# A change to a kernel

A Trainium2 kernel in raw Bass. Each change is traced through the code before it is run; then its result is given, and at the end why.

## The inputs

From the reference program:

~~~python
D_MODEL = 1024
BATCH = 1
SEQ = 256
DEPTH = 2
MEM_TOKENS = 256
GRID_W = 64
A_HEADS = 4
A_HEAD_DIM = D_MODEL // 8
A_WIDTH = A_HEADS * A_HEAD_DIM
A_CONV = 5
A_CHUNK = 128
B_HEADS = 8
B_HEAD_DIM = D_MODEL // 16
B_WIDTH = B_HEADS * B_HEAD_DIM
NA_ROWS = 8
NA_COLS = 16
C_HEADS = 8
C_HEAD_DIM = D_MODEL // 16
C_WIDTH = C_HEADS * 2 * C_HEAD_DIM
Q_BLOCK = 128
X_HEADS = 4
X_HEAD_DIM = D_MODEL // X_HEADS
FFN_HIDDEN = -(-8 * D_MODEL // (3 * 256)) * 256
ROPE_THETA = 10000.0
LN_EPS = 1e-5
DEEPNORM_ALPHA = (2 * DEPTH) ** 0.25
DEEPNORM_BETA = (8 * DEPTH) ** -0.25
N_EVEN = (DEPTH + 1) // 2
N_ODD = DEPTH // 2
EVEN_IN = 4 * A_WIDTH + 4 * A_HEADS + 3 * B_WIDTH
STATE_NEG = -1e30
CTX_LEN = 256
HEAD_DIM = 64
GROUP_W = D_MODEL // 4
N_HEADS = GROUP_W // HEAD_DIM
N_KV_HEADS = N_HEADS // 2
GQ = N_HEADS // N_KV_HEADS
KV_W = N_KV_HEADS * HEAD_DIM
IN_W = 5 * GROUP_W + 2 * (GROUP_W + 2 * KV_W)
SHORT_CONV = 3
CONF_CONV = 31
WINDOW = 128
N_EXPERTS = 16
EPS = 1e-6
def setup_inputs(seed=0):
    out = dict(first_inputs(seed))
    for name, value in second_inputs(seed + 1).items():
        if name != "x":
            out[name + "_2"] = value
    return out
def setup_inputs(seed=0):
    import zlib
    import numpy as np
    out = dict(_drawn_inputs(seed))
    spreads = {}
    factors = {'even_rpb': 8.0,
     'odd_lambda': 7.376,
     'odd_subln_g': 7.491,
     'ada_b_2': 3.68,
     'norm1_g_2': 8.0,
     'norm2_g_2': 45.183,
     'conv_b_b_2': 64.0,
     'conv_ln_g_2': 200.0,
     'conv_ln_b_2': 200.0,
     'sink_2': 8.0,
     'q_norm_g_2': 189.024,
     'k_norm_g_2': 64.0,
     'final_g_2': 200.0,
     'conv_b_w_2': 3.478}
    for name, (base, spread) in spreads.items():
        noise = np.random.default_rng([zlib.crc32(name.encode()), seed]).standard_normal(out[name].shape)
        drawn = base * np.exp(spread * noise) if base else spread * noise
        out[name] = __import__('jax').numpy.asarray(drawn.astype(out[name].dtype))
    for name, factor in factors.items():
        out[name] = (out[name] * factor).astype(out[name].dtype)
    return out
~~~

## The kernel

This version passes the check below. Parts that the changes do not touch are left out, as marked.

~~~python
import math
from contextlib import ExitStack
import numpy as np
import concourse.bass as bass
from concourse import mybir
F32 = mybir.dt.float32
F32R = mybir.dt.float32r
ALU = mybir.AluOpType
ACT = mybir.ActivationFunctionType
AX = mybir.AxisListType
P = 128
D = 1024
KC = D // P
SEQ = 256
# ... lines 15 to 36 left out
UK, UN = 4, 512
# ... lines 38 to 61 left out
def weight_plan(w):
    units = []
    def block(key, mat, n0, n1, kc=KC):
        m = mat.rearrange("(c p) n -> p c n", p=P)
        for h in range(0, kc, UK):
            units.append((key + (h // UK,), m[:, h:min(h + UK, kc), n0:n1]))
    def matrix(key, mat, kc=KC):
        n = mat.shape[1]
        for b in range(0, n, UN):
            block(key + (b // UN,), mat, b, min(b + UN, n), kc)
    def halves_first(key, mat):
        m = mat.rearrange("(c p) n -> p c n", p=P)
        for h in range(2):
            for b in range(D // UN):
                units.append((key + (b, h), m[:, UK * h:UK * h + UK, UN * b:UN * b + UN]))
    def ada_half(layer, g, h):
        ada = w["ada_w_2"][layer].rearrange("(c p) n -> p c n", p=P)
        for j in range(4):
            c = 4 * g + j
            units.append((("ada", layer, g, h, j), ada[:, UK * h:UK * h + UK, UN * c:UN * c + UN]))
    e = w["even_w_in"][0]
    for b, n0 in enumerate((0, 512, 1024, 1536, 2064, 2576, 3088)):
        block(("even_in", b), e, n0, n0 + 512)
    for b in range(3):
        block(("mem_kv", 0, b), w["mem_wkv"][0], UN * b, UN * b + UN)
    halves_first(("even_out",), w["even_w_out"][0])
    for layer in range(DEPTH):
# ... lines 89 to 100 stand in the diff
            ada_half(layer, 0, h)
        halves_first(("mem_o", layer), w["mem_wo"][layer])
        for b in range(0, FFN, UN):
            n = min(UN, FFN - b)
            block(("gate", layer, b // UN), w["ffn_w_gu"][layer], b, b + n)
            block(("up", layer, b // UN), w["ffn_w_gu"][layer], FFN + b, FFN + b + n)
            if b // UN < 4:
                ada_half(layer, 1 + b // UN // 2, b // UN % 2)
        matrix(("down", layer), w["ffn_w_down"][layer], FC)
    for layer in range(DEPTH):
        for b, n0, n1 in IN2_BLOCKS:
            block(("in2", layer, b), w["w_in_2"][layer], n0, n1)
        matrix(("out2", layer), w["w_out_2"][layer])
        units.append((("experts", layer), None))
    return units
def experts_per_group(layer):
    return 2 if layer == 0 else 4
# ... lines 118 to 136 left out
def home_loads(layer):
    homes = first_homes(layer)
    ring = [k for k, h in enumerate(homes) if h == "ring"]
# ... lines 140 to 144 left out
    def mark(self, kind, key, n=1):
        self.count[kind] = self.count.get(kind, 0) + n
        assert (kind, key) not in self.seen, (kind, key)
# ... lines 148 to 150 left out
def build(nc, w, out, table, stop=None):
# ... lines 152 to 155 left out
    place = {u: i for i, u in enumerate(split_units)}
    unit_at, n = {}, 0
    ring_pos, unit_of_pos, ring_signals, signalled = {}, [], [], [0] * RING
    for key, _ in units:
        unit_at[key] = n
# ... lines 161 to 174 left out
    with ExitStack() as ctx:
        def sb(name, shape):
            return ctx.enter_context(nc.sbuf_tensor(name, shape, F32))
        def sem(name):
            return ctx.enter_context(nc.semaphore(name))
        def both(name, shape):
            with nc.sbuf_tensor(name, shape, F32) as plain:
                pass
            return plain, ctx.enter_context(nc.sbuf_tensor(name + "_r", shape, F32R))
        ring, ring_r = both("ring", [P, RING, UK, UN])
# ... lines 185 to 233 left out
        kT = area(10240, 8, SEQ)
# ... lines 235 to 313 left out
        def signal(kind, key, n=1):
# ... lines 315 to 327 left out
        def expert_home(layer, k):
# ... lines 329 to 341 left out
            v = ring_pos[unit_at[("experts", layer)] + k]
            return wide_of(v % RING), ring_in[v % RING], 16 * ring_signals[v]
        def pair_home(layer, p):
            v = ring_pos[unit_at[("experts", layer)] + len(moe_units(layer)) + 2 * p]
# ... lines 346 to 350 left out
        def last_home(layer, k):
            v = ring_pos[unit_at[("experts", layer)] + len(moe_units(layer)) * (NE // experts_per_group(layer) - 1) + k]
# ... lines 353 to 358 left out
        last_fill, last_reader, last_out = [None], {}, {}
        def full(key):
            b, n = fills[key]
            return bank_full[b], n
        def freed(key):
            return bank_free[fills[key][0]], 1
        def bank_of(key):
            return bank[fills[key][0]]
        block = ctx.enter_context(nc.Block())
        def unit(stage, i, q, k, scale, v, y, keys=256, bias=None, sink_at=None, size=512, parts=None):
            return dict(deep=4 if size == 1024 else 2, key=(stage, i), n=i, q=q, k=k, scale=scale, v=v, y=y, keys=keys, bias=bias, sink=sink_at, size=size, parts=parts)
        def half(t, c, j, n0=0, n=SEQ):
            return t[64 * j:64 * j + 64, c, n0:n0 + n]
        na_units = [unit("na", h, [half(b_qkT, h // 2, h % 2)], [[half(b_qkT, 4 + h // 2, h % 2)]], 64 ** -0.5,
                         [b_v[:, kb, 64 * h:64 * h + 64] for kb in range(2)],
                         [(y1T[64 * (h % 2):64 * (h % 2) + 64, 4 + h // 2, :], 64 * (h % 2))],
                         bias=nab[:, :, h, :], parts=[tuple(v[64 * (h % 2):64 * (h % 2) + 64, 4 + h // 2] for v in (x_hi, y1_lo))]) for h in range(B_HEADS)]
        def probs_of(u):
            if u["size"] == 1024 and u["n"] % 4 >= 2:
                m = u["n"] % 4
                return xT[:, 2 * m - 4:2 * m - 2, :].rearrange("p a b -> p (a b)")[:, 0:2 * u["keys"]].rearrange("p (a b) -> p a b", a=2)
            return area(u["n"] % 2 * u["size"], 2, u["keys"])
        def probsT_of(u):
            return area(2048 + u["n"] % 2 * u["size"], u["keys"] // P, 256)
        ml_units = [unit("ml", h, None, None, P ** -0.5, [a_v[:, kb, P * h:P * h + P] for kb in range(2)],
                         [(y1T[:, h, :], 0)], parts=[(x_hi[:, h], y1_lo[:, h])]) for h in range(A_HEADS)]
# ... lines 385 to 388 left out
        def block2_units(layer):
            us = []
            for s in range(2 if layer == 0 else 1):
                for kind in range(2):
                    for h in range(N_HEADS):
                        kv = h // 2
                        tok = [0, SEQ] if s == 0 else [SEQ]
                        us.append(unit(f"mix{layer}", len(us), [half(qk, 4 * kind + h % 2, kv, SEQ * s)],
# ... lines 397 to 399 left out
                                       keys=256 * len(tok), size=1024, bias=con("winmask").rearrange("p (t k) -> p t k", t=2)
# ... lines 401 to 408 left out
        def mem_units(layer):
            return [unit(f"mem{layer}", h, [qT[:, 2 * h, :], qT[:, 2 * h + 1, :]],
                         [[kT[:, 2 * h, :], kT[:, 2 * h + 1, :]]], X_HD ** -0.5,
                         [v_rows[:, kb, X_HD * h:X_HD * h + X_HD] for kb in range(2)],
                         [(y1T[:, 2 * h, :], 0), (y1T[:, 2 * h + 1, :], 0)], parts=[(x_hi[:, c], y1_lo[:, c]) for c in (2 * h, 2 * h + 1)]) for h in range(X_HEADS)]
        @block.tensor
        def _(pe):
            def open_bank(key, b):
                fills[key] = (b, filled[b] + 1)
                if filled[b]:
                    pe.wait_ge(bank_free[b], filled[b])
                filled[b] += 1
                return bank[b]
            dense = [0]
            def dense_bank(key):
                dense[0] += 1
                return open_bank(key, dense[0] % 4)
            side = [0]
            def side_bank(key):
                side[0] += 1
                return open_bank(key, 4 + side[0] % 4)
            def weights(key):
                slot, loaded, n = slot_of(unit_at[key])
                pe.wait_ge(loaded, n)
                return ring[:, slot]
            def w_block(key, kc=KC):
                halves = [weights(key + (h,)) for h in range(-(-kc // UK))]
                return lambda c: halves[c // UK][:, c % UK]
            def filled_now(key):
                b, n = fills[key]
                last_fill[0] = (bank_full[b], n)
                return bank_full[b], 1
            def read(key, n):
                for h in range(n):
                    last_reader[unit_at[key + (h,)]] = last_fill[0]
            def split_weights(key, h):
                u = unit_at[key + (h,)]
                return u, hi_of(u), ring_r[:, slot_of(u)[0]]
            def chunk_split(u, c):
                pe.wait_ge(*after("w_lo", (u, c)))
            def passes(dst, w_parts, x_parts, first, last):
                (w_hi, w_lo), (v_hi, v_lo) = w_parts, x_parts
                pe.matmul(dst, w_hi, v_hi, start=first, stop=False)
                pe.matmul(dst, w_lo, v_hi, start=False, stop=False)
                return pe.matmul(dst, w_hi, v_lo, start=False, stop=last)
            def half_through(key, h, mm):
                halves_read[0] += 1
                last_reader[unit_at[key + (h,)]] = (half_read, halves_read[0])
                mm.then_inc(half_read, 1)
            def project_T(key, src, width=512, new_bank=dense_bank):
                for _ in project_T_halves(key, src, width, new_bank):
                    pass
            def project_T_halves(key, src, width=512, new_bank=dense_bank):
                out_banks = [new_bank(key + ("out", j)) for j in range(width // 256)]
                last_out[key] = key + ("out", len(out_banks) - 1)
                for h in range(2):
                    u, hi, lo = split_weights(key, h)
                    for j, b in enumerate(out_banks):
                        for m in range(2):
                            c0 = (2 * j + m) * P
                            for c in range(UK):
                                if j == m == 0:
                                    chunk_split(u, c)
                                mm = passes(b[:, SEQ * m:SEQ * m + SEQ], (hi[:, c, c0:c0 + P], lo[:, c, c0:c0 + P]), src(UK * h + c),
                                            h == m == c == 0, h == m == 1 and c == UK - 1)
                        if h == 1:
                            mm.then_inc(*filled_now(key + ("out", j)))
                    if h == 0:
                        half_through(key, 0, mm)
# ... lines 478 to 483 stand in the diff
                for h in range(2):
                    u, hi, lo = split_weights(key, h)
                    for t in range(T2):
                        for c in range(UK * h, UK * h + UK):
                            if t == 0:
                                chunk_split(u, c - UK * h)
                            mm = passes(out_banks[t][:, :], tuple(v[:, t * P:t * P + P] for v in src(c)), (hi[:, c - UK * h], lo[:, c - UK * h]),
                                        c == 0, c == KC - 1)
                        if h == 1:
                            mm.then_inc(*filled_now(key + ("out", t)))
                    if h == 0:
                        half_through(key, 0, mm)
                        yield
                last_reader[unit_at[key + (1,)]] = last_fill[0]
                yield
            def project_rows_tiles(key, src):
                out_banks = [open_bank(key + ("out", t), 4 + t) for t in range(T2)]
                last_out[key] = key + ("out", T2 - 1)
                for h in range(2):
                    u, hi, lo = split_weights(key, h)
                    for t in range(T2):
                        for c in range(UK * h, UK * h + UK):
                            if t == 0:
                                chunk_split(u, c - UK * h)
                            mm = passes(out_banks[t][:, :], tuple(v[:, t * P:t * P + P] for v in src(c)), (hi[:, c - UK * h], lo[:, c - UK * h]),
                                        c == 0, c == KC - 1)
                        if h == 1:
                            mm.then_inc(*filled_now(key + ("out", t)))
                            if t == T2 - 1:
                                last_reader[unit_at[key + (1,)]] = last_fill[0]
                            yield
                    if h == 0:
                        half_through(key, 0, mm)
                        yield
            def rows_by_tile(keys, src, before_tile):
                parts = {}
                for t in range(T2):
                    for i, key in enumerate(keys):
                        before_tile(t, i)
                        b = dense_bank(key + ("out", t))
                        for h in range(2):
                            if t == 0:
                                parts[i, h] = split_weights(key, h)
                            u, hi, lo = parts[i, h]
                            for c in range(UK * h, UK * h + UK):
                                if t == 0:
                                    chunk_split(u, c - UK * h)
                                mm = passes(b[:, :], tuple(v[:, t * P:t * P + P] for v in src(c)), (hi[:, c - UK * h], lo[:, c - UK * h]),
                                            c == 0, c == KC - 1)
                        mm.then_inc(*filled_now(key + ("out", t)))
                        if t == T2 - 1:
                            last_out[key] = key + ("out", t)
                            for h in range(2):
                                last_reader[unit_at[key + (h,)]] = last_fill[0]
            def project_rows(key, src, kc=KC, new_bank=dense_bank, ready=None, tile_ready=None):
                out_banks = [new_bank(key + ("out", t)) for t in range(T2)]
                last_out[key] = key + ("out", T2 - 1)
                n_units = -(-kc // UK)
                parts = {}
                def unit_through(h, t):
                    if t == 0:
                        parts[h] = split_weights(key, h)
                    u, hi, lo = parts[h]
                    for c in range(UK * h, min(UK * h + UK, kc)):
                        if t == 0:
                            if ready:
                                ready(c)
                            chunk_split(u, c - UK * h)
                        mm = passes(out_banks[t][:, :], tuple(v[:, t * P:t * P + P] for v in src(c)), (hi[:, c - UK * h], lo[:, c - UK * h]),
                                    c == 0, c == kc - 1)
                    return mm
                for h in range(n_units - 2):
                    for t in range(T2):
                        mm = unit_through(h, t)
                    half_through(key, h, mm)
                for t in range(T2):
                    if tile_ready:
                        tile_ready(t)
                    for h in (n_units - 2, n_units - 1):
                        mm = unit_through(h, t)
                        if h == n_units - 2 and t == T2 - 1:
                            half_through(key, h, mm)
                    mm.then_inc(*filled_now(key + ("out", t)))
                last_reader[unit_at[key + (n_units - 1,)]] = last_fill[0]
            def y_parts(c):
                return x_hi[:, c], y1_lo[:, c]
            def first_halves(key, src=y_parts):
                for nb in range(2):
                    u, hi, lo = split_weights(key + (nb,), 0)
                    for t in range(T2):
                        b = dense_bank(key + (nb, "out", t))
                        for c in range(UK):
                            if t == 0:
                                chunk_split(u, c)
                            mm = passes(b[:, :], tuple(v[:, t * P:t * P + P] for v in src(c)), (hi[:, c], lo[:, c]), c == 0, False)
                    half_through(key + (nb,), 0, mm)
                    yield
            def second_halves(key, src=y_parts):
                parts = {}
                for t in range(T2):
                    for nb in range(2):
                        if t == 0:
                            parts[nb] = split_weights(key + (nb,), 1)
                        u, hi, lo = parts[nb]
                        k = key + (nb, "out", t)
                        for c in range(UK, KC):
                            if t == 0:
                                chunk_split(u, c - UK)
                            mm = passes(bank_of(k)[:, :], tuple(v[:, t * P:t * P + P] for v in src(c)), (hi[:, c - UK], lo[:, c - UK]),
                                        False, c == KC - 1)
                        mm.then_inc(bank_full[fills[k][0]], 1)
                        last_out[key + (nb,)] = k
                        last_fill[0] = (bank_full[fills[k][0]], fills[k][1])
                        if t == T2 - 1:
                            last_reader[unit_at[key + (nb, 1)]] = last_fill[0]
            def to_T(key, rows, tiles, new_bank=dense_bank):
                for t in tiles:
                    for h in range(2):
                        b = new_bank(key + (t, h))
                        for c in range(4):
                            mm = pe.transpose(b[:, P * c:P * c + P], rows(t)[:, (4 * h + c) * P:(4 * h + c + 1) * P], ident)
                        mm.then_inc(*filled_now(key + (t, h)))
            def x_parts(c):
                return x_hi[:, c], x_lo[:, c]
            def m_parts(c):
                return m_hi[:, c], m_lo[:, c]
            def scores(u):
                parts = 1 if u["keys"] == 256 else 2
                for part in range(parts):
                    b = open_bank(("s",) + u["key"] + (part,), 4 + u["n"] % 2 if parts == 1 else (4, 2)[u["n"] % 2] + part)
                    for t in (range(2) if parts == 1 else [part]):
                        for kb in range(len(u["k"])):
                            at = 256 * (t if parts == 1 else kb)
# ... lines 617 to 621 left out
            def turn(u):
                pe.wait_ge(*after("probs", u["key"]))
                pr = probs_of(u)
                for part in range(u["keys"] // 256):
# ... lines 626 to 631 left out
                    mm.then_inc(*filled_now(key))
# ... lines 633 to 659 left out
            for b in (0, 1):
                project_T(("even_in", b), x_parts)
                if b == 0:
                    pe.wait_ge(*after("mem_in", 0))
                    to_T(("memT",), lambda t: mem_rows[:, t, :], range(T2), side_bank)
            pe.wait_ge(*after("gate_w_hi", 0))
            for kind in range(2):
                g = dense_bank(("gates", kind))
                for d in range(2):
                    for c in range(KC):
                        at = slice(8 * kind + 4 * d, 8 * kind + 4 * d + 4)
                        mm = passes(g[0:4, 256 * d:256 * d + 256], (gate_w_hi[:, c, at], gate_w_lo[:, c, at]), x_parts(c),
# ... lines 672 to 674 left out
            project_T(("even_in", 3), x_parts)
            pe.wait_ge(*after("gate_rows", 0))
            g = open_bank(("gate_cols",), 7)
# ... lines 678 to 683 left out
            def mlstm_scores(h):
                b = open_bank(("cb", h), 6)
# ... lines 686 to 691 left out
                b = open_bank(("s", "ml", h, 0), 4 + h % 2)
# ... lines 693 to 695 left out
            project_T(("even_in", 4), x_parts)
# ... lines 697 to 699 left out
            project_T(("even_in", 5), x_parts)
# ... lines 701 to 712 left out
            def memory_halves():
                for b in range(2):
                    yield from project_T_halves(("mem_kv", 0, b), m_parts)
                yield from project_rows_halves(("mem_kv", 0, 2), m_parts)
                yield from first_halves(("even_out",))
# ... lines 718 to 722 left out
            def norm_T(i, tiles=range(T2), two_banks=False):
                for t in tiles:
                    for h in range(2):
                        pe.wait_ge(*after("x_ready" if h else "x_half", (i, t)))
                        b = open_bank(("xT", i, t, h), 6 + h) if two_banks else side_bank(("xT", i, t, h))
                        for c in range(4):
                            mm = pe.transpose(b[:, P * c:P * c + P], x[:, t, (4 * h + c) * P:(4 * h + c + 1) * P], ident)
                        mm.then_inc(*filled_now(("xT", i, t, h)))
            def ada_rows(l, g, h):
# ... lines 732 to 734 left out
                else:
                    b = open_bank(key, 5 + g) if g else dense_bank(key)
                ws = [weights(key + (h, j)) for j in range(4)]
                for k in range(UK):
                    for j in range(4):
                        mm = pe.matmul(b[32 * j:32 * j + 32, :], scT[:, UK * h + k, :], ws[j][:, k],
                                       start=(h == 0 and k == 0), stop=(h == 1 and k == UK - 1))
                if h == 0:
                    half_through(("ada", l, g, 0), 3, mm)
                else:
                    mm.then_inc(*filled_now(key))
                for j in range(4):
                    last_reader[unit_at[key + (h, j)]] = last_fill[0] if h else (half_read, halves_read[0])
            def ada_T(l, g):
                pe.wait_ge(*after("mods_rows", (l, g)))
                b = open_bank(("modsT", l, g), 4)
                for q in range(4):
                    mm = pe.transpose(b[:, P * q:P * q + P], mods_rows[g % 2][:, P * q:P * q + P], ident)
                mm.then_inc(*filled_now(("modsT", l, g)))
            second_halves(("even_out",))
            for layer in range(DEPTH):
                if layer == 1:
                    def tile_there(t, i):
                        if i == 0:
                            pe.wait_ge(*after("xT", (2, t, 1)))
                        elif t == 0:
                            norm_T(2, [1])
                    rows_by_tile([("odd_in", 4), ("odd_in", 5)], x_parts, tile_there)
                    for b in range(4):
                        project_T(("odd_in", b), x_parts)
                        for j in range(2):
                            i = 2 * b + j
                            pe.wait_ge(*after("proj", ("raw", i)))
                            r = open_bank(("rot", i), 4 + j)
                            pe.matmul(r[:, :], con("rot32"), raw.rearrange("p a b -> p (a b)"), start=True, stop=True)\
                              .then_inc(*filled_now(("rot", i)))
                    pe.wait_ge(*after("rope_out", 7))
                    pe.wait_ge(*after("proj", ("odd_in", 5, "out", 1)))
                    def diff_scores(u):
                        for m in range(2):
                            h = u["n"]
                            b = open_bank(("s",) + u["key"] + (m,), (4, 2)[h % 2] + m)
                            for t in range(2):
                                mm = pe.matmul(b[:, 256 * t:256 * t + 256], half(qT, h, m)[:, t * P:t * P + P],
                                               half(kT, h, m), start=True, stop=True)
                            mm.then_inc(*filled_now(("s",) + u["key"] + (m,)))
                    def value_rows(u):
                        pe.wait_ge(*after("probsT", u["key"]))
                        b = open_bank(("o",) + u["key"], (7, 1)[u["n"] % 2])
                        for t in range(T2):
                            for kb in range(2):
                                mm = pe.matmul(b[:, P * t:P * t + P], probsT_of(u)[:, kb, P * t:P * t + P], u["v"][kb],
                                               start=(kb == 0), stop=(kb == 1))
                        mm.then_inc(*filled_now(("o",) + u["key"]))
                    def turn_o(t):
                        for g in range(2):
                            pe.wait_ge(*after("oT", ("o_norm", g, t)))
                            b = dense_bank(("oT", g, t))
                            for h in range(4):
                                mm = pe.transpose(b[:, P * h:P * h + P], o_rows[:, t, 512 * g + P * h:512 * g + P * h + P], ident)
# ... lines 795 to 815 stand in the diff
                for t in range(T2):
                    next(last_block)
                    norm_T(n0, [t], two_banks=True)
                next(last_block)
                pe.wait_ge(*after("xT", (n0, T2 - 1, 1)))
                for b in range(2):
                    project_T(("mem_q", layer, b), x_parts)
                if layer == 0:
                    pe.wait_ge(*after("sc_silu", 0))
                ada_rows(layer, 0, 0)
                pe.wait_ge(*after("proj", ("mem_q", layer, 1, "out", 1)))
                first = first_halves(("mem_o", layer))
                def behind_head(i):
                    if i == 1:
                        ada_rows(layer, 0, 1)
                    elif i >= 3:
                        pe.wait_ge(*after("oT", (f"mem{layer}", 1)))
                        next(first)
# ... lines 834 to 838 left out
                for b in range(-(-FFN // UN)):
                    width = min(UN, FFN - b * UN)
                    project_T(("gate", layer, b), x_parts, width)
                    project_T(("up", layer, b), x_parts, width)
# ... lines 843 to 850 left out
                if layer == DEPTH - 1:
# ... lines 852 to 854 left out
                    for j in range(4):
                        b = open_bank(("hc", j), 4 + j)
# ... lines 857 to 860 left out
                        mm.then_inc(*filled_now(("hc", j)))
# ... lines 862 to 868 left out
            for layer in range(DEPTH):
# ... lines 870 to 872 left out
                def gate_rows_of(kind):
                    for s in range(seqs):
                        pe.wait_ge(*after("diag", (layer, kind, s)))
                        for h in range(2):
                            b = dense_bank(("gbc", layer, kind, s, h))
                            pe.matmul(b[:, :], con("ones"), (diag, diag_2)[s][:, 4 * h:4 * h + 4, :].rearrange("p a b -> p (a b)"),
                                      start=True, stop=True).then_inc(*filled_now(("gbc", layer, kind, s, h)))
                def gate_slots():
                    banks = [dense_bank(("gbc", layer, 1, h)) for h in range(2)]
                    pe.wait_ge(*after("sel", 0))
                    for s in range(seqs):
                        pe.wait_ge(*after("diag", (layer, 1, s)))
                        for h in range(2):
                            mm = pe.matmul(banks[h][:, :], sel[:, s] if seqs == 2 else con("ones"),
                                           diag_2[:, 4 * h:4 * h + 4, :].rearrange("p a b -> p (a b)"), start=(s == 0), stop=(s == seqs - 1))
                            if s == seqs - 1:
                                mm.then_inc(*filled_now(("gbc", layer, 1, h)))
# ... lines 890 to 898 left out
                if layer == 0:
# ... lines 900 to 906 left out
                    for j in range(4):
                        b = open_bank(("h", layer, 0, j), 4 + j)
# ... lines 909 to 911 left out
                        mm.then_inc(*filled_now(("h", layer, 0, j)))
                    for name, at, b in early:
                        chunk_half(name, b, wb0, at - IN2_BLOCKS[0][1], 0, False)\
                            .then_inc(bank_full[fills[("c", layer, name)][0]], 1)
                        last_fill[0] = full(("c", layer, name))
                else:
                    for t in range(4):
                        pe.wait_ge(*after("xhat", (layer, 0, t)))
                    for c in range(KC):
# ... lines 921 to 923 left out
                        mm.then_inc(*filled_now(("h", layer, 0, c)))
                def chunk_there(c):
                    pe.wait_ge(*after("hT_odd" if c % 2 else "hT", (layer, 0, c)))
                def chunk(name, wb, at, n=n_tok):
# ... lines 928 to 932 left out
                    mm.then_inc(*filled_now(("c", layer, name)))
                def queries(name, wb, j):
# ... lines 935 to 940 left out
                    mm.then_inc(*filled_now(("c", layer, name)))
                def values2(name, wb, at):
# ... lines 943 to 947 left out
                    mm.then_inc(*filled_now(("c", layer, name)))
                def square_sums2(names):
                    for name in names:
# ... lines 951 to 954 left out
                        pe.matmul(b[:, 0:n], con("blk64"), sq[:, i, 0:n], start=True, stop=True).then_inc(*filled_now(("qss", layer, name)))
                def rotations(names):
                    for name in names:
                        pe.wait_ge(*(after("proj", ("qk", layer, name)) if name[0] == "c" else after("rms", ("qk", layer, name))))
                        b = open_bank(("rot2", layer, name), 6 + int(name[2]))
                        pe.matmul(b[:, 0:SEQ], con("rot16"), qk[:, QK_AT[name], 0:SEQ], start=True, stop=True)\
                          .then_inc(*filled_now(("rot2", layer, name)))
                def turn_conv():
                    for c in range(2):
                        pe.wait_ge(*after("uconv", (layer, c)))
                    for tp in range(seqs):
# ... lines 966 to 970 left out
                        mm.then_inc(*filled_now(("u", layer, tp)))
                for blk, n0, n1 in IN2_BLOCKS:
                    wb = wb0 if (layer, blk) == (0, "b") else w_block(("in2", layer, blk))
                    if blk in "dc":
# ... lines 975 to 983 left out
                        if blk == "d":
# ... lines 985 to 994 left out
                            mm.then_inc(*filled_now(("refold", layer)))
# ... lines 996 to 1005 left out
                for c in range(2):
# ... lines 1007 to 1009 left out
                    mm.then_inc(*filled_now(("ub", layer, c)))
# ... lines 1011 to 1019 left out
                def turn_rows(k):
# ... lines 1021 to 1025 left out
                    mm.then_inc(*filled_now(("xr", layer, k)))
                def route(k):
# ... lines 1028 to 1032 left out
                    mm.then_inc(*(signal("routed", (layer, k)) if k < 2 * n_half - 1 else filled_now(("logits", layer))))
                for nb in range(2):
                    wb = w_block(("out2", layer, nb))
                    for t in tiles:
# ... lines 1037 to 1040 left out
                        mm.then_inc(*filled_now(("out2", layer, nb, "out", t)))
# ... lines 1042 to 1056 left out
                mm.then_inc(*filled_now(("affT", layer)))
# ... lines 1058 to 1062 left out
                mm.then_inc(*filled_now(("posT", layer)))
# ... lines 1064 to 1154 left out
        def _(sp):
# ... lines 1156 to 1169 left out
            for key, view in units:
# ... lines 1171 to 1174 left out
                if key[0] == "experts":
# ... lines 1176 to 1186 left out
                    def read_through(n):
                        sp.wait_ge(m["quarters"], n)
                        sp.sem_inc(m["loads"], 1)
                    for k in home_loads(layer):
                        if homes[k] == "ring":
                            sp.wait_ge(*last_reader[unit_of_pos[ring_pos[u + k] - RING]])
# ... lines 1193 to 1242 left out
                elif before is not None:
                    sp.wait_ge(*last_reader[before])
# ... lines 1245 to 1251 left out
        def _(pool):
# ... lines 1253 to 1273 left out
            for i, u in enumerate(split_units):
# ... lines 1275 to 1277 left out
                whole, lo = (r[:, slot_of(u)[0], 0:kc, 0:n] for r in (ring, ring_r))
                pool.wait_ge(*after("w_hi", u))
                for c in range(kc):
                    pool.tensor_tensor(lo[:, c], whole[:, c], hi_of(u)[:, c, 0:n], ALU.subtract).then_inc(*signal("w_lo", (u, c)))
# ... lines 1282 to 1295 left out
            def link(ins):
                steps[0] += 1
                ins.then_inc(pool_step, 1)
                pool.wait_ge(pool_step, steps[0])
# ... lines 1300 to 1312 left out
            for layer in range(DEPTH):
# ... lines 1314 to 1341 left out
                pool.sem_inc(*signal("short", layer))
# ... lines 1343 to 1347 left out
        def _(act):
            steps = [0]
            def link(ins):
                steps[0] += 1
                ins.then_inc(act_step, 1)
                act.wait_ge(act_step, steps[0])
            split, hold = [0], [len(split_units)]
            def split_through(n):
                while split[0] < min(n + 1, hold[0]):
# ... lines 1357 to 1360 left out
                    if i >= HI_SLOTS:
                        act.wait_ge(*last_reader[split_units[i - HI_SLOTS]])
                    act.wait_ge(loaded, count)
                    act.activation(hi_of(u)[:, 0:kc, 0:n_col], ring[:, slot, 0:kc, 0:n_col], ACT.Copy).then_inc(*signal("w_hi", u))
                    split[0] += 1
            def follow(block_key, last=True):
                h = 0
                while block_key + (h,) in unit_at:
                    more = block_key + (h + 1,) in unit_at
                    if more or last:
                        split_through(place[unit_at[block_key + (h,)]] + HI_SLOTS)
                    h += 1
# ... lines 1373 to 1378 left out
            def evac(key, dst, func=ACT.Copy):
# ... lines 1380 to 1388 left out
                act.sem_inc(*freed(key))
                if projected and key == last_out[block_key]:
                    follow(block_key)
            def done(kind, key):
                act.sem_inc(*signal(kind, key))
            def to_T(key, event, dst, t):
                for h in range(2):
                    act.wait_ge(*full(key + (h,)))
                    act.activation(dst[:, 4 * h:4 * h + 4, t * P:t * P + P], bank_of(key + (h,))[:, :].rearrange("p (a b) -> p a b", a=4),
                                   ACT.Copy).then_inc(*signal("xT_hi", event + (h,)))
# ... lines 1399 to 1416 left out
            def exps(u, scale_in=True):
                parts = 1 if u["keys"] == 256 else 2
# ... lines 1419 to 1422 left out
                for t in range(2):
                    if u["bias"] is None:
                        key = ("s",) + u["key"] + (0 if parts == 1 else t,)
                        act.wait_ge(*full(key))
                        src = bank_of(key)[:, 0:512] if parts == 2 else bank_of(key)[:, 256 * t:256 * t + 256]
# ... lines 1428 to 1432 left out
                    if u["bias"] is None and (parts == 2 or t == 1):
                        act.sem_inc(*freed(key))
# ... lines 1435 to 1438 left out
            def evac_T(u):
                if u["n"] >= 2:
                    act.wait_ge(*full(("o", u["key"][0], u["n"] - 2)))
                for part in range(u["keys"] // 256):
# ... lines 1443 to 1479 left out
            link(act.activation(gcols[:, 0].rearrange("p a b c -> p (a b c)"), g[:, 0:16], ACT.Copy))
            link(act.activation(gcols[:, 1].rearrange("p a b c -> p (a b c)"), g[:, 16:32], ACT.Exp))
            act.sem_inc(*freed(("gate_cols",)))
# ... lines 1483 to 1509 left out
            def evac_memory(layer, b):
                if b < 2:
                    for j in range(2):
                        c = 4 * b + 2 * j
                        evac(("mem_kv", layer, b, "out", j), kT[:, c:c + 2, :])
                else:
                    for t in range(T2):
                        evac(("mem_kv", layer, b, "out", t), v_rows[:, t, 512 * (b - 2):512 * (b - 2) + 512])
            def memory_beside(i):
                if i in (2, 4, 6):
                    evac_memory(0, i // 2 - 1)
                elif 0 < i < 7:
                    split_through(place[unit_at[("mem_kv", 0, i // 2, 0)]] + HI_SLOTS)
            attend(na_units, beside=memory_beside)
            for layer in range(DEPTH):
                if layer == 1:
# ... lines 1526 to 1528 left out
                    for t in range(T2):
                        for b in (4, 5):
                            key = ("odd_in", b, "out", t)
                            act.wait_ge(*full(key))
                            link(act.activation(v_rows[:, t, 512 * (b - 4):512 * (b - 4) + 512], bank_of(key)[:, :], ACT.Copy))
                            act.sem_inc(*freed(key))
                            done("proj", key)
                            if t == T2 - 1:
                                follow(("odd_in", b))
                    for b in range(4):
                        for j in range(2):
                            i = 2 * b + j
                            follow(("odd_in", b), last=False)
# ... lines 1542 to 1546 left out
                            link(act.activation(raw.rearrange("p a b -> p (a b)"), bank_of(("odd_in", b, "out", j))[:, :], ACT.Copy))
                            done("proj", ("raw", i))
                        follow(("odd_in", b))
                    def diff_exps(u):
                        act.wait_ge(*after("nmax", u["key"]))
                        for m in range(2):
                            for t in range(2):
                                key = ("s",) + u["key"] + (m,)
                                link(act.activation(diff_probs(u, m)[:, t, :], bank_of(key)[:, 256 * t:256 * t + 256], ACT.Exp,
                                                    bias=small[:, u["n"] % 2, 2 * m + t:2 * m + t + 1], scale=u["scale"],
                                                    accum_out=small[:, u["n"] % 2, 4 + 2 * m + t:5 + 2 * m + t]))
                            act.sem_inc(*freed(key))
                        done("probs_exp", u["key"])
                    def o_squares(u):
                        h = u["n"]
                        act.wait_ge(*after("oT", ("o_rows", h)))
                        for t in range(T2):
# ... lines 1564 to 1572 stand in the diff
                            o_squares(diff_units[i - 3])
                    act.wait_ge(*after("var", "diff"))
                    act.activation(o_std, o_var, ACT.Sqrt).then_inc(*signal("rstd", "diff"))
                    for t in range(T2):
                        for g in range(2):
# ... lines 1578 to 1589 stand in the diff
                    evac(("mem_kv", layer, 3, "out", t), v_rows[:, t, 512:1024])
                hold[0] = place[unit_at[("mem_o", layer, 0, 0)]]
                for b in range(2):
                    for j in range(2):
                        c = 4 * b + 2 * j
                        evac(("mem_q", layer, b, "out", j), qT[:, c:c + 2, :])
                        done("proj", ("mem_q", layer, b, "out", j))
                def two_units():
                    if layer:
                        act.wait_ge(*full(("modsT", 0, 2)))
                    evac(("ada", layer, 0), mods_rows[0])
                    done("mods_rows", (layer, 0))
                    hold[0] += 2
                    split_through(hold[0])
                attend(mem_units(layer), two_units)
                hold[0] = len(split_units)
                split_through(place[unit_at[("mem_o", layer, 1, 1)]])
                roots_and_T(n0 + 1, follow_halves(("mem_o", layer)))
# ... lines 1608 to 1610 left out
                for k in range(FC // 2):
                    b, j = k // 2, k % 2
                    key = ("gate", layer, b, "out", j)
                    follow(("gate", layer, b), last=False)
# ... lines 1615 to 1618 left out
                    act.sem_inc(*freed(key))
                    done("silu", (layer, k))
                    if key == last_out[key[:-2]]:
                        follow(("gate", layer, b))
                        follow(("up", layer, b))
                        for i in range(2 * b, k + 1):
                            act.wait_ge(*after("h_full", (layer, i)))
                            c = 2 * i
                            hi = hT_hi[0][:, c:c + 2] if c < 16 else hT_hi[1][:, c - 16:c - 14]
                            product = bank_of(("up", layer, i // 2, "out", i % 2))[:, :].rearrange("p (a b) -> p a b", a=2)
                            act.activation(hi, product, ACT.Copy).then_inc(*signal("h_hi", (layer, i)))
                        if b in (1, 3):
# ... lines 1631 to 1633 left out
                            elif layer:
# ... lines 1635 to 1657 left out
            for layer in range(DEPTH):
# ... lines 1659 to 1675 left out
                def tile_squares(key, ts):
                    act.activation(small[:, 0, 15:16], con("ones")[:, 0:1], ACT.Sqrt)
                    for k, t in enumerate(ts):
# ... lines 1679 to 1687 left out
                def hidden_T(kind, ns):
                    for c in range(0, KC, 2):
# ... lines 1690 to 1694 left out
                        act.sem_inc(*freed(("h", layer, kind, c)))
# ... lines 1696 to 1703 left out
                else:
                    for j in (0, 2):
# ... lines 1706 to 1711 left out
                        act.sem_inc(*freed(key))
# ... lines 1713 to 1716 left out
                for i in range(2):
# ... lines 1718 to 1720 left out
                    act.sem_inc(*freed(key))
# ... lines 1722 to 1748 left out
                act.sem_inc(*freed(key))
# ... lines 1750 to 1764 left out
                for i in range(2):
# ... lines 1766 to 1769 left out
                    act.sem_inc(*freed(key))
                    done("ab_in", (layer, 4 + i))
                act.wait_ge(*full(("ub", layer, 1)))
                for c in range(2):
# ... lines 1774 to 1777 left out
                    act.sem_inc(*freed(key))
                    done("yb", (layer, c))
                attend(block2_units(layer))
                for k in range(2 * len(tiles)):
# ... lines 1782 to 1790 left out
                    act.sem_inc(*freed(key))
# ... lines 1792 to 1800 left out
                with act.Fori(0, NE // G) as i:
# ... lines 1802 to 1807 left out
                    act.activation(moe_g[:, 0:n], bank[4][:, 0:n], ACT.Copy).then_inc(m["g_sb"], 1)
# ... lines 1809 to 1816 left out
        def _(dve):
            steps = [0]
            def link(ins):
                steps[0] += 1
                ins.then_inc(dve_step, 1)
                dve.wait_ge(dve_step, steps[0])
            def done(kind, key):
                dve.sem_inc(*signal(kind, key))
            def drop(key):
                dve.sem_inc(*freed(key))
# ... lines 1827 to 1890 left out
            def maxima(u):
                parts = 1 if u["keys"] == 256 else 2
# ... lines 1893 to 1925 left out
            def output(u, gate=None):
                key = ("o",) + u["key"]
                dve.wait_ge(*full(key))
                for i, (y, p0) in enumerate(u["y"]):
# ... lines 1930 to 1933 left out
                    if u["parts"] is not None:
                        hi, lo = u["parts"][i]
# ... lines 1936 to 2060 left out
            for layer in range(DEPTH):
# ... lines 2062 to 2145 left out
                for k in range(FC // 2):
# ... lines 2147 to 2151 left out
                    if key == last_out[key[:-2]]:
                        for i in range(k // 2 * 2, k + 1):
                            dve.wait_ge(*after("h_hi", (layer, i)))
                            hi = hT_hi[0][:, 2 * i:2 * i + 2] if i < 8 else hT_hi[1][:, 2 * i - 16:2 * i - 14]
# ... lines 2156 to 2221 left out
            for layer in range(DEPTH):
# ... lines 2223 to 2376 left out
                dve.sem_inc(m["sum_free"], n_sum)
# ... lines 2378 to 2481 left out
def consts():
# ... lines 2483 to 2488 left out
    for name, r in (("rot32", 32), ("rot16", 16)):
        m = np.zeros((P, P), np.float32)
        lo = p[(p // r) % 2 == 0]
# ... lines 2492 to 2520 left out
def layout(a):
# ... lines 2522 to 2525 left out
    parts = {
# ... lines 2527 to 2555 left out
~~~

## The check

Each version is built for the chip and then run in the instruction-level simulator with its race detector on. The run must end, and the outputs must be finite and agree with the reference within bounds. A version can fail by a data race, a semaphore race, a deadlock, NaN or inf, wrong values, a read of memory that it has not written, or a refusal by the build. The simulator fills memory that was never written with NaN and refuses most reads of bytes that still belong to an earlier tile. The race detector takes semaphore waits and drains, with what follows from them, as order. Queue order serves between TensorE's matmuls and transposes, except in the row-tile case below; on another engine it does not order a compute instruction's write after an earlier compute instruction's read, whatever the distance. It also counts as data races, when nothing orders them, two engines on one PSUM bank and 32-partition quadrant, reads included; two matmuls from different row tiles of one tiling mode into one bank and quadrant; and two Pool instructions in which different Q7 cores both read or both write the same 16 partitions, the cores being counted from each operand's start partition. A wait on an engine's compute instruction covers its earlier compute instructions. Most reads of SBUF or PSUM bytes last written under another tensor's name are refused, padding included.

## Change 1, to the kernel above

~~~diff
--- before.py
+++ after.py
@@ -89,12 +89,13 @@
         if layer == 1:
             for b in (4, 5, 0, 1, 2, 3):
                 block(("odd_in", b), w["odd_w_in"][0], UN * b, UN * b + UN)
-            block(("mem_kv", layer, 0), w["mem_wkv"][layer], 0, UN)
+            for b in range(2):
+                block(("mem_kv", layer, b), w["mem_wkv"][layer], UN * b, UN * b + UN)
             matrix(("odd_out",), w["odd_w_out"][0])
         if layer == 0:
             block(("mem_kv", 0, 3), w["mem_wkv"][0], 3 * UN, 4 * UN)
         else:
-            for b in range(1, 4):
+            for b in range(2, 4):
                 block(("mem_kv", layer, b), w["mem_wkv"][layer], UN * b, UN * b + UN)
         matrix(("mem_q", layer), w["mem_wq"][layer])
         for h in range(2):
@@ -478,6 +479,25 @@
                         yield
                 last_reader[unit_at[key + (1,)]] = last_fill[0]
                 yield
+            def project_T_columns(key, src, b):
+                last_out[key] = key + ("out", 1)
+                parts = [split_weights(key, h) for h in range(2)]
+                for j in range(2):
+                    out = open_bank(key + ("out", j), b)
+                    for h, (u, hi, lo) in enumerate(parts):
+                        for m in range(2):
+                            c0 = (2 * j + m) * P
+                            for c in range(UK):
+                                if j == m == 0:
+                                    chunk_split(u, c)
+                                mm = passes(out[:, SEQ * m:SEQ * m + SEQ], (hi[:, c, c0:c0 + P], lo[:, c, c0:c0 + P]), src(UK * h + c),
+                                            h == m == c == 0, h == m == 1 and c == UK - 1)
+                        if h == 1:
+                            mm.then_inc(*filled_now(key + ("out", j)))
+                        elif j == 1:
+                            half_through(key, 0, mm)
+                        yield
+                last_reader[unit_at[key + (1,)]] = last_fill[0]
             def project_rows_halves(key, src, new_bank=dense_bank):
                 out_banks = [new_bank(key + ("out", t)) for t in range(T2)]
                 last_out[key] = key + ("out", T2 - 1)
@@ -795,21 +815,23 @@
                             mm.then_inc(*filled_now(("oT", g, t)))
                     for u in diff_units[:2]:
                         diff_scores(u)
+                    keys = project_T_columns(("mem_kv", layer, 0), m_parts, 0)
                     for i in range(C_HEADS + 1):
                         if i + 2 < C_HEADS:
                             diff_scores(diff_units[i + 2])
+                        if i in (1, 2, 4, 5):
+                            next(keys)
                         if i < C_HEADS:
                             turn(diff_units[i])
                         if i:
                             value_rows(diff_units[i - 1])
-                    memory = project_T_halves(("mem_kv", layer, 0), m_parts, new_bank=side_bank)
+                    next(keys, None)
+                    memory = project_T_halves(("mem_kv", layer, 1), m_parts, new_bank=side_bank)
                     for t in range(T2):
                         next(memory)
                         turn_o(t)
                     out_proj(("odd_out",), tile_ready=lambda t: pe.wait_ge(*after("y_lo", (1, t))))
                 n0 = 3 * layer
-                if layer == 1:
-                    project_T(("mem_kv", layer, 1), m_parts, new_bank=side_bank)
                 if layer == 1:
                     project_rows(("mem_kv", layer, 2), m_parts, new_bank=side_bank)
                 last_block = project_rows_tiles(("mem_kv", layer, 3), m_parts)
@@ -1564,9 +1586,16 @@
                             ins = act.activation(raw[:, t, 0:P], o_rows[:, t, P * h:P * h + P], ACT.Square, accum_out=o_ssq[:, t, h:h + 1])
                         link(ins)
                         done("ssq", h)
+                    def memory_keys(j):
+                        key = ("mem_kv", layer, 0, "out", j)
+                        act.wait_ge(*full(key))
+                        link(act.activation(kT[:, 2 * j:2 * j + 2, :], bank_of(key)[:, :].rearrange("p (a b) -> p a b", a=2), ACT.Copy))
+                        act.sem_inc(*freed(key))
                     for i in range(C_HEADS + 3):
                         if i < C_HEADS:
                             diff_exps(diff_units[i])
+                        if i in (4, 7):
+                            memory_keys((i - 4) // 3)
                         if 0 <= i - 1 < C_HEADS:
                             evac_T(diff_units[i - 1])
                         if i >= 3:
@@ -1578,12 +1607,13 @@
                             act.wait_ge(*full(("oT", g, t)))
                             act.activation(x_hi[:, 4 * g:4 * g + 4, P * t:P * t + P], bank_of(("oT", g, t))[:, :].rearrange("p (a b) -> p a b", a=4),
                                            ACT.Copy, scale=lam[:, 6:7]).then_inc(*signal("y_hi", (g, t)))
-                    evac_memory(layer, 0)
+                    follow(("mem_kv", layer, 0))
+                    evac_memory(layer, 1)
                 n0 = 3 * layer
                 name = ("even_out", "odd_out")[layer]
                 roots(n0, follow_blocks((name, 0), (name, 1)) if layer else follow_halves((name,)))
-                for b in range(1, 3 if layer else 1):
-                    evac_memory(layer, b)
+                if layer:
+                    evac_memory(layer, 2)
                 follow(("mem_kv", layer, 3), last=False)
                 for t in range(T2):
                     to_T(("xT", n0, t), (n0, t), x_hi, t)
~~~

### Trace

1. The diff, hunk by hunk.
   - `weight_plan`: for layer 1, `mem_kv` block 1 moves from after `odd_out` to before it. The number of units is unchanged.
   - `project_T_columns`: a new PE generator. It takes one PSUM bank `b` for both output pairs j in turn, yields four times, and touches `half_read`, `bank_full` and `last_reader`.
   - The PE diff loop runs that generator on bank 0 for `mem_kv` 0, at i = 1, 2, 4, 5. Block 1 takes block 0's former place beside `turn_o`, and the later `project_T` of block 1 goes.
   - ACT: `memory_keys(j)` at i = 4 and 7 copies bank 0 to `kT[:, 2j:2j+2]`. `follow` of block 0 and `evac_memory(layer, 1)` come after the `y_hi` loop, and only block 2 remains after `roots`.

2. Unit order. Call odd_in 3's second half place p. The plan is now mem0 at p+1 and p+2, mem1 at p+3 and p+4, odd_out at p+5 to p+8, mem2 at p+9 and p+10, mem3 after that. PE takes mem0, mem1, odd_out, mem2, mem3. The orders agree.

3. Is mem1 split before PE asks for it? `follow(("odd_in", b))` at b = 3 splits up to p+HI_SLOTS, and the next split comes only with `follow(("mem_kv", layer, 0))`, after the `oT` banks that PE fills behind mem1's first half. So HI_SLOTS must reach mem1. Its value is left out, but `rows_by_tile` bounds it. Tile 0 uses both halves of blocks 4 and 5 before `last_reader` for block 4 is reached at t = 1, while `act.wait_ge(*last_reader[split_units[i - HI_SLOTS]])` guards each split. With three slots the passing kernel would stop there, so HI_SLOTS is at least 4 and p+3, p+4 are split before the diff loop.

4. Is odd_out split? `follow` of block 0 gives p+5 and p+6. `evac_memory(layer, 1)` then ends in `if projected and key == last_out[block_key]: follow(block_key)`, giving p+7 and p+8. Its full wait is on mem1's second half, which PE issues before `turn_o(1)`. All of odd_out is reached without waiting on odd_out. The two odd_out blocks then lead to mem2 and mem3, and `evac_memory(layer, 2)` leads on to mem_q.

5. The generator by hand.
   - i = 1: it opens bank 0 for j = 0 and runs h = 0, m = 0 and 1, c = 0..3. Only the very first matmul starts.
   - i = 2: h = 1; the last matmul stops and increments `bank_full[0]`.
   - i = 4: `open_bank` waits on `bank_free[0]`, then j = 1, h = 0, ending in `half_through(key, 0, mm)`.
   - i = 5: h = 1 and the second fill.

   The m = 1 half has no start of its own. The Trainium skill on PSUM says that the first start clears bits over the whole 2 KiB bank on the written quadrants, so those columns are first overwritten and then added to. `chunk_split` at j = m = 0 covers all eight chunks before any j = 1 use.

6. Does the wait at i = 4 close a cycle? PE has issued `diff_scores(6)` and needs ACT's `memory_keys(0)`. That follows `diff_exps(4)`, whose scores went out at PE i = 2; out 0 was full at i = 2. ACT i = 3 needs `turn(2)` and value rows 0, issued at PE i = 2 and i = 1. The DVE loop is left out; could nmax 4 need value rows 3, which PE issues after this wait? Those need `evac_T` of unit 3, which ACT issues after `diff_exps(4)`, so that dependence would already stop the passing kernel. There is no cycle. For j = 1, ACT i = 7 needs scores 7 and out 1, both from PE i = 5.

7. Does another diff step use bank 0? Scores use `(4, 2)[h % 2] + m`, thus 4, 5, 2, 3; values use `(7, 1)`. The bank in `turn` is left out, and if it were 0, PE at i = 1 would wait behind a half-filled bank. The same `turn` serves 256-key heads beside `first_halves`, which keeps dense banks 0 to 3 open, which suggests a side bank but does not prove it. Later `dense_bank` users wait on the free count, which ACT raises at i = 7.

8. Is `kT` overwritten while scores read it? `diff_scores` reads `half(kT, h, m)`, chunk h. At ACT i = 4 chunks 0 and 1 are replaced; `full` for out 0 waits on a matmul issued at PE i = 2, behind scores 0 to 4. At i = 7 chunks 2 and 3 are replaced, behind scores 2 and 3. By the check a wait on an engine's compute instruction covers its earlier compute instructions. Scores still running touch chunks 5 to 7, so the bytes are disjoint. The rope writes came before PE's `after("rope_out", 7)`, hence before these copies. `evac_memory(layer, 1)` fills chunks 4 to 7 after every score.

9. Do other tensors share `kT[:, 0:4]`? `raw`, the scratch of `o_squares`, is refilled while early rotated keys are already held, so it is separate. `o_rows` has 2048 columns, and where it lies is not printed. `diff_probs` is not printed. The m_hi and m_lo operands were read after the diff loop before, so their bytes stay live through it.

10. `last_reader` of mem0's second half is set by `next(keys, None)`, when `last_fill[0]` belongs to value rows 7 rather than to bank 0. Is this wrong? It is a later PE fill, so a waiter sees more than it needs. ACT uses it only in `follow` after the `y_hi` loop; SP uses it for a later load, and value rows 7 need no such load. Late but sound.

11. Side banks. Two fewer `side_bank` calls shift mem2 by two banks. `open_bank` keeps the free counts, and ACT evacuates mem2 before `to_T` of the norms, so banks 4 to 7 are released in an order that PE can follow.

12. New operands: ACT reads fp32 PSUM into SBUF as [128, 2, 256] from 512 columns, which is legal. `memory_keys` finishes with `link` before `act.sem_inc(*freed(key))`, so the bank is released after the copy has completed.

13. Weighing: no printed line gives a fault. The riskiest new access is the early write of `kT[:, 0:2]` during the diff heads, closed by `act.wait_ge(*full(key))` behind scores 0 to 4. The remaining doubt is the bank hidden in `turn` and the unprinted aliases. The forecast is a pass.

Verdict before the run: it passes the check (chance of passing: 85 in 100).

### Result

The version passed the check.

## Why change 1 passed

A near version deadlocked:

~~~text
DeadlockException: Deadlock detected!
simulate(): machine quiescent with 60 timeline(s) still parked — deadlock:
  core 0 I-10299: parked on SemWait { wait: SyncWait { sync_type: semaphore, id: 249, ant_name: Some("half_read"), wait_mode: sem_ge_imm, wait_value: Some(47), wait_reg: None }, receive_overhead_ns: 0 }
  core 0 I-11545: parked on SemWait { wait: SyncWait { sync_type: semaphore, id: 156, ant_name: Some("w_hi"), wait_mode: sem_ge_imm, wait_value: Some(87), wait_reg: None }, receive_overhead_ns: 35 }
[cut]
~~~

From that version to this one:

~~~diff
--- before.py
+++ after.py
@@ -1596,5 +1596,5 @@
                             diff_exps(diff_units[i])
                         if i in (4, 7):
-                            memory_keys(i // 4)
+                            memory_keys((i - 4) // 3)
                         if 0 <= i - 1 < C_HEADS:
                             evac_T(diff_units[i - 1])
~~~

One bank serves both output pairs, so the copies must come in fill order. On PE at i = 4, `open_bank(key + ("out", j), b)` for j = 1 waits on `bank_free[0]`. The release it needs is the `act.sem_inc(*freed(key))` in `memory_keys` for out 0. The line `memory_keys((i - 4) // 3)` gives 0 at i = 4 and 1 at i = 7. Out 0 is full from PE i = 2, so ACT drains it and PE refills the bank.

The near version's `memory_keys(i // 4)` gives 1 at both trips. At i = 4 ACT then waits for the second fill of bank 0, while PE cannot start that fill before ACT has released the first: a cycle in the code. The part of the message shown, two of 60 parked timelines, names neither this bank nor either of these two waits. Its parked waits, `half_read` at 47 and `w_hi` at 87, are likely downstream: PE's `half_through` at j = 1 is never reached, and weight splits stop with ACT.

The other risk is overwriting rotated keys. `act.wait_ge(*full(key))` sits behind scores 0 to 4 for out 0 and behind all eight for out 1, while chunks 0 and 1, then 2 and 3, are replaced. The rule, that a bank's fill must be drained before its next fill, comes from `open_bank`.

On a chip. No chip run of this version is shown, and a pass in the simulator leaves that open.

The trace in hindsight. The forecast was right. Step 6 decided it: the wait at i = 4 needs `memory_keys(0)`, whose fill went out at i = 2. It took the argument as 0 without working out `(i - 4) // 3`, the one expression in which the near version differs.

Step 7 rested on the unseen bank in `turn`, step 9 on unprinted aliases such as `diff_probs`, and step 6 on a left-out DVE loop. The pass settles these for the simulator: no deadlock and no reported clobbering. Step 3's bound of at least 4 on HI_SLOTS is inferred from `rows_by_tile`.

To carry over. When one PSUM bank is refilled in turn for several outputs, work out the index expression on the draining engine at each trip, and check that the drain before each refill names the fill already complete.
